# A change to a kernel

A Trainium2 kernel in raw Bass. Each change is traced through the code before it is run; then its result is given, and at the end why.

## The inputs

From the reference program:

~~~python
D_MODEL = 1024
BATCH = 1
SEQ = 512
DEPTH = 1
N_MIXERS = 2
RMS_EPS = 1e-6
DN_HEAD_DIM = 128
DN_HEADS = D_MODEL // DN_HEAD_DIM
DN_WIDTH = DN_HEADS * DN_HEAD_DIM
DN_CONV = 4
DN_CHUNK = 64
DN_IN = 4 * DN_WIDTH + 2 * DN_HEADS
SWA_HEAD_DIM = 64
SWA_HEADS = D_MODEL // SWA_HEAD_DIM
SWA_KV_HEADS = SWA_HEADS // 8
SWA_GROUP = SWA_HEADS // SWA_KV_HEADS
SWA_QKV = (SWA_HEADS + 2 * SWA_KV_HEADS) * SWA_HEAD_DIM
WINDOW = 128
SWA_BLOCK = WINDOW
NUM_BUCKETS = 32
MAX_DISTANCE = 128
D_FF = 4 * D_MODEL
N_DN_LAYERS = (DEPTH + N_MIXERS - 1) // N_MIXERS
N_SWA_LAYERS = DEPTH // N_MIXERS
NSA_HEADS = 8
NSA_KV_GROUPS = 2
NSA_HPG = NSA_HEADS // NSA_KV_GROUPS
NSA_HEAD_DIM = 64
NSA_WIDTH = NSA_HEADS * NSA_HEAD_DIM
NSA_KV_WIDTH = NSA_KV_GROUPS * NSA_HEAD_DIM
CMP_BLOCK = 32
CMP_STRIDE = 16
CMP_HIDDEN = 128
SLC_BLOCK = 64
SLC_TOPK = 16
WINDOW_2 = 512
N_BRANCH = 3
FORCED_SCORE = 1.0e4
MLA_HEADS = 8
MLA_NOPE_DIM = 64
MLA_ROPE_DIM = 32
MLA_V_DIM = 64
Q_BLOCK = 128
def setup_inputs(seed=0):
    out = dict(first_inputs(seed))
    for name, value in second_inputs(seed + 1).items():
        if name != "x":
            out[name + "_2"] = value
    return out
def setup_inputs(seed=0):
    import zlib
    import numpy as np
    out = dict(_drawn_inputs(seed))
    spreads = {}
    factors = {'norm_mix': 2.87,
     'norm_mlp': 3.322,
     'norm_final': 3.005,
     'dn_norm_w': 4.762,
     'ada_b_2': 8.0,
     'norm_g_2': 8.0,
     'cmp_pos_2': 8.0,
     'cmp_k_w1_2': 7.184,
     'cmp_k_w2_2': 6.742,
     'q_norm_g_2': 8.0,
     'w_q_up_2': 3.256,
     'kv_norm_g_2': 8.0,
     'final_norm_g_2': 2.818}
    for name, (base, spread) in spreads.items():
        noise = np.random.default_rng([zlib.crc32(name.encode()), seed]).standard_normal(out[name].shape)
        drawn = base * np.exp(spread * noise) if base else spread * noise
        out[name] = __import__('jax').numpy.asarray(drawn.astype(out[name].dtype))
    for name, factor in factors.items():
        out[name] = (out[name] * factor).astype(out[name].dtype)
    return out
~~~

## The kernel

This version passes the check below. Parts that the changes do not touch are left out, as marked.

~~~python
from contextlib import ExitStack
import numpy as np
import concourse.bass as bass
from concourse import mybir
P = 128
D = 1024
T = 512
KT = D // P
CH = T // P
H = 8
FF = 4 * D
QUARTERS = FF // D
EPS = 1e-6
RING = 4
# ... lines 15 to 19 left out
U_TWO = U_MLP + 2 * KT * QUARTERS
QH, DK = 8, 64
MN, MR = 64, 32
MD = MN + MR
CMP_BLOCK, CMP_STRIDE, CMP_HID = 32, 16, 128
NC = T // CMP_STRIDE - CMP_BLOCK // CMP_STRIDE + 1
NCP = 32
QW = QH * DK
# ... lines 28 to 31 left out
AT_CKV = AT_CQ + 256
AT_KR = AT_CKV + P
AT_ZM = AT_KR + MR
# ... lines 35 to 41 stand in the diff
MAGIC = 1.5 * 2.0 ** 23
LEVELS = [1, 2, 4, 8, 16, 32, 64]
NL = len(LEVELS)
def side_by_side(parts):
    cols, at, blocks = {}, 0, []
    for name, block in parts.items():
        cols[name] = (at, at + block.shape[1])
# ... lines 49 to 64 left out
def shape_constants_2():
# ... lines 66 to 69 left out
    seen = (blk * CMP_STRIDE + CMP_BLOCK - 1 <= t) & (blk < NC)
    parts["cmp_neg"] = np.where(seen, 0.0, NEG).reshape(P, -1)
    parts["cmp_one"] = (seen * 1.0).reshape(P, -1)
    for name, rows, first, width in (("rot", P, 0, 64), ("rot_m", P, 64, 32)):
# ... lines 74 to 79 left out
    for name, first, width in (("freq", 0, 64), ("freq_m", 64, 32)):
        half = width // 2
        inv = np.float32(10000.0) ** (-np.arange(half, dtype=np.float32) / np.float32(half))
# ... lines 83 to 91 left out
def build(nc, A, out, const_cols, const2_cols):
    F32, F32R = mybir.dt.float32, mybir.dt.float32r
    ALU, ACT, AX = mybir.AluOpType, mybir.ActivationFunctionType, mybir.AxisListType
    ctx = ExitStack()
    with ctx:
# ... lines 97 to 105 left out
        xT = sb("xT", [P, KT, T])
        hhi = sb("hhi", [P, KT, T], F32R)
        hlo = sb("hlo", [P, KT, T], F32R)
        stage = sb("stage", [P, RING, KT, P])
        whi = sb("whi", [P, RING, KT, P], F32R)
        wlo = sb("wlo", [P, RING, KT, P], F32R)
# ... lines 112 to 114 left out
        K = {n: const[:, a:b] for n, (a, b) in const_cols.items()}
        vec = sb("vec", [P, NVEC])
        mod = sb("mod", [P, 4 * KT])
# ... lines 118 to 141 left out
        cols = [sb(f"cols{b}", [P, 12, CH]) for b in range(2)]
        low = sb("low", [P, CH, P])
# ... lines 144 to 149 left out
        inv = sb("inv", [P, CH, P])
# ... lines 151 to 171 left out
        K2 = {n: const2[:, a:b] for n, (a, b) in const2_cols.items()}
# ... lines 173 to 177 left out
        table = sb("table", [P, 4, T])
        cn = sb("cn", [P, 3, T])
        krT_at = place[0]
        krT = sb("krT", [P, T])
        identb, negb = sb("identb", [P, P], BF16), sb("negb", [P, P], BF16)
# ... lines 183 to 191 left out
        amax = sb("amax", [P, 8])
        aneg = sb("aneg", [P, 8])
        asum = sb("asum", [P, 8])
        ainv = sb("ainv", [P, 8])
# ... lines 196 to 213 left out
        o_nsa = sb("o_nsa", [P, CH, QW])
        qm = sb("qm", [P, 2, T])
        km = sb("km", [P, 2, T])
# ... lines 217 to 220 left out
        prob = sb("prob", [P, 2, T])
        probT = sb("probT", [P, 2, T])
        v_mla = sb("v_mla", [P, CH, QW])
        wq = sb("wq", [P, 2, 2, MD])
        wk = sb("wk", [P, 2, MN])
        wv = sb("wv", [P, QH, DK])
        gated = sb("gated", [P, 2, T])
        o_mla = at("o_mla", [P, CH, QW], F32, kT2_at)
        qraw = at("qraw", [P, 2, T], F32, q2T_at)
        qcos, qsin = (at(n, [P, T], F32, q2T_at + (2 + b) * T * 4) for b, n in enumerate(("qcos", "qsin")))
# ... lines 231 to 248 left out
        ps = ctx.enter_context(nc.psum_tensor("ps", [P, 8, T], F32))
        U = [ps[:, 0, :], ps[:, 1, :]]
        s = {}
        for name in """const_in x_in vec_in vec_tr vec_col xtr xev out_done
            w_hi w_lo w_used u_free
            n_sq n_stat n_sqrt n_rstd n_h n_hi n_lo
            ba_ev ba_tr ba_col gate_in gate_act gate_dve gate_ps gate_ready half_ready
            conv0 conv1 tanh seq_ready ztanh z_ready dz_in g_col dps dexp dmask sqs ss_ps norm_dve norm_act
# ... lines 257 to 263 stand in the diff
        w_in = [sem(f"w_in{r}") for r in range(RING)]
        w1_in = [sem(f"w1_in{b}") for b in range(2)]
        wq_in = [sem(f"wq_in{b}") for b in range(2)]
        tiles = range(KT)
        STEPS = {
# ... lines 269 to 281 stand in the diff
            "dve": ["mod", "mod gain 1", "mod gain 2", "var 1", "var 2", "inv 2"]
                   + ["h 0"] + [f"{what} {k - d}" for k in range(1, KT) for what, d in (("h", 0), ("norm low", 1))]
                   + [f"norm low {KT - 1}", "inv 1"] + [f"x normed {k}" for k in tiles]
                   + ["bf16"] + [f"table {n}" for n in range(9)] + ["positions", "post gate", "post vs", "post vw", "window k",
                      "gates", "inv cq", "cq 0", "cq 1", "sin kr", "post kr", "window v", "inv ckv", "ckv",
# ... lines 287 to 294 stand in the diff
            return STEPS[who].index(name) + 1
        def lane(who):
            count = [0]
            def done(ins, name):
                assert STEPS[who][count[0]] == name, (who, STEPS[who][count[0]], name)
                count[0] += 1
                ins.then_inc(s[who + "_steps"], 1)
            return done
        def after(eng, who, name):
            eng.wait_ge(s[who + "_steps"], step_count(who, name))
# ... lines 305 to 318 left out
        w_out2_T = A["w_out_2"][0].rearrange("(k p) c -> p k c", p=P)
        SCALE, SCALE_M = DK ** -0.5, MD ** -0.5
# ... lines 321 to 323 left out
            return t.rearrange("p (q h n) -> p q h n", q=CH, n=NCP)
        def windows(t, w):
            v = t.rearrange("p (n l) -> p n l", l=CMP_STRIDE)
# ... lines 327 to 332 stand in the diff
            for c in range(CH):
                sp.dma_start(xn[:, c, :], A["x"][0, c * P:(c + 1) * P, :]).then_inc(s["x_in"], 16)
                if c == 0:
                    sp.dma_start(const[:, :], A["consts"]).then_inc(s["const_in"], 16)
            for name, r in VEC_ROWS.items():
                src = A[name]
                if len(src.shape) == 2:
                    src = src.rearrange("a c -> (a c)")
                sp.dma_start(rows[VEC_AT[name]:VEC_AT[name] + r, 0, :],
                             src.rearrange("(r p) -> r p", p=P)).then_inc(s["vec_in"], 16)
            for tap in range(4):
                sp.dma_start(rows[tap * 24:(tap + 1) * 24, 1, :],
# ... lines 345 to 354 stand in the diff
            load(3, 3, w_in_T[:, :, 2 * D:2 * D + P])
            with sp.Fori(0, H - 1) as h:
                for j, (sec, ahead) in enumerate(((Q, 1), (KK_, 1), (ZZ, 0), (VV, 1))):
                    load(h * 4 + 4 + j, j, w_in_T[:, :, bass.ds((h + ahead) * P + sec * D, P)])
# ... lines 359 to 361 left out
            sp.wait_ge(s["w_used"], U_OUT + 1)
            ada_T = A["ada_w_2"][0].rearrange("(k p) c -> p k c", p=P)
            def mod_rows(kk):
                sp.wait_ge(s["mod_done"], kk * 3 + 3)
# ... lines 366 to 376 left out
            sp.wait_ge(s["w_used"], U_TWO)
# ... lines 378 to 385 left out
            for a, name in enumerate(TWO):
                n = U_TWO + a
                if name[0] == "q":
                    m = int(name[1])
                    sp.wait_ge(s["w_lo"], n - RING + 1)
                    for half in range(2):
                        c = m * DK + half * 4 * DK
                        sp.dma_start(stage[:, n % RING, :, half * DK:(half + 1) * DK], w_in2_T[:, :, c:c + DK])\
                            .then_inc(w_in[n % RING], 16)
# ... lines 395 to 397 left out
                if a == 4:
                    after(sp, "dve", f"x normed {KT - 1}")
                    for w, name1 in enumerate(("k", "v")):
                        for half in range(2):
                            sp.dma_start(w1[w][half * DK:(half + 1) * DK],
                                         A[f"cmp_{name1}_w1_2"][0].rearrange("(l d) h -> d l h", d=DK)).then_inc(w1_in[w], 16)
# ... lines 404 to 409 left out
            sp.dma_start(wv[:, :, :], kv_up[:, :, MN:]).then_inc(s["wv_in"], 16)
            def latent_weights(h, par, wait=True):
                if wait:
                    sp.wait_ge(s["p_ps"], h - 1)
                sp.dma_start(wq[:, par], q_up[bass.ds(h, 1)].rearrange("h p k c -> p (h k) c")).then_inc(wq_in[par], 16)
                sp.dma_start(wk[:, par], k_up[bass.ds(h, 1), :, 0:MN].rearrange("h r c -> r (h c)")).then_inc(wq_in[par], 16)
            latent_weights(0, 0, False)
# ... lines 417 to 429 stand in the diff
                    sp.dma_start(out[c * P:(c + 1) * P, half * 512:(half + 1) * 512],
                                 y[:, c, half * 512:(half + 1) * 512]).then_inc(s["out_done"], 16)
# ... lines 432 to 444 stand in the diff
                act.activation(sqn[:, k % 2], xT[:, k], ACT.Square).then_inc(s["n_sq"], 1)
            def norm_rest(m):
                act.wait_ge(s["n_stat"], (m + 1) * KT)
                act.activation(rs[:, :], ps[:, 2, :], ACT.Sqrt, bias=K["eps"][:, 0:1]).then_inc(s["n_sqrt"], 1)
            def norm_hi(m):
                for k in range(KT):
                    act.wait_ge(s["n_h"], m * KT + k + 1)
                    act.activation(hhi[:, k], hf[:, k % 2], ACT.Copy).then_inc(s["n_hi"], 1)
            act.wait_ge(s["const_in"], 16)
            for k in range(KT):
                act.wait_ge(s["xtr"], k + 1)
                act.activation(xT[:, k], ps[:, 3 + k % 4, :], ACT.Copy).then_inc(s["xev"], 1)
# ... lines 457 to 464 left out
            def tap0(h, seq):
# ... lines 466 to 469 left out
                act.activation(acc[:, :], ps[:, (0, 1, 1)[seq], :], ACT.Copy,
                               scale=convw[:, 9 + seq, bass.ds(h, 1)]).then_inc(s["conv0"], 1)
# ... lines 472 to 474 left out
            def squares(h, w, src):
# ... lines 476 to 527 left out
            def head(h, par, last):
                first = known(h, 0)
# ... lines 530 to 636 left out
            for a, name in enumerate(TWO):
                act.wait_ge(s["w_used"], U_TWO + a + 1)
                src = ps[:, (U_TWO + a) % 2, :]
# ... lines 640 to 672 left out
                if name == "q2":
                    after(act, "pe", "hidden v")
                    done(act.activation(hid[:, 1, 0], ps[:, 5, 0:2 * NCP].rearrange("p (g n) -> p g n", g=2),
                                        ACT.Tanh, scale=0.5), "tanh v")
            after(act, "dve", "less max")
# ... lines 678 to 700 stand in the diff
                act.wait_ge(s["at_done"], j * 32 + 1)
                for par in range(2):
                    act.activation(qh[:, par:par + 1], q2T[:, bass.ds(j * 2 + par, 1), :], ACT.Copy)\
                        .then_inc(s["q_staged"], 1)
                def between(i):
                    if i % 8 == 1 and i > 1:
                        u = i // 8 - 1
                        act.wait_ge(s["w_used"], j * 4 + U_Z + u + 1)
                        if u:
                            act.wait_ge(s["z_done"], j * 4 + u)
# ... lines 711 to 730 stand in the diff
                done(act.activation(osqr[:, m % 2], xT[:, m], ACT.Square), f"out squares {m}")
            after(act, "pe", f"out sums {KT - 1}")
            done(act.activation(ors[:, :], ps[:, 2, :], ACT.Sqrt, bias=K["eps"][:, 0:1]), "out root")
            for k in range(KT):
                after(act, "pe", f"back {k}")
                done(act.activation(y[:, :, k * P:(k + 1) * P], ps[:, 4 + k % 2, :].rearrange("p (c i) -> p c i", c=CH),
# ... lines 737 to 745 stand in the diff
            split_lo(2, 2, BA_N)
            for k in range(KT):
                pool.wait_ge(s["n_hi"], k + 1)
                pool.tensor_tensor(hlo[:, k], hf[:, k % 2], hhi[:, k], ALU.subtract).then_inc(s["n_lo"], 1)
# ... lines 750 to 761 left out
                pool.tensor_tensor(gd[:, :, :], bc_mid(K[("after", "upto")[w]], CH), bc(gcol[:, :], P), ALU.mult)\
# ... lines 763 to 818 left out
            for a, name in enumerate(TWO):
# ... lines 820 to 825 left out
                if name in ROPE:
# ... lines 827 to 833 left out
                        after(pool, "dve", "cq 1")
                    done(pool.tensor_tensor(rcos[:, r % 2], raw[:, AUX.index(name) % 3],
                                            table[:, 3 if name == "kr" else 1], ALU.mult), f"cos {name}")
# ... lines 837 to 854 stand in the diff
            dve.tensor_copy(vec[:, :], ps[:, 7, 0:NVEC]).then_inc(s["vec_col"], 1)
            dve.tensor_copy(convw[:, :, :], ps[:, 7, P:P + 96].rearrange("p (a h) -> p a h", h=H))\
                .then_inc(s["vec_col"], 1)
# ... lines 858 to 869 left out
            def tap(h, seq, t):
                u = h * 3 + seq
                dve.wait_ge(s["conv0"], u + 1) if t == 1 else dve.wait_ge(s["conv1"], u * 3 + t - 1)
                dve.scalar_tensor_tensor(out=acc[:, t:T], in0=ps[:, (0, 1, 1)[seq], 0:T - t],
                                         scalar=convw[:, (3 - t) * 3 + seq, bass.ds(h, 1)], in1=acc[:, t:T],
                                         op0=ALU.mult, op1=ALU.add).then_inc(s["conv1"], 1)
# ... lines 876 to 971 left out
                dve.tensor_tensor(inv[:, :, :], bc_mid(K["ident"], CH), lev[:, 0], ALU.subtract)\
                    .then_inc(s["inv_ready"], 1)
                dve.wait_ge(s["inv_ps"], h + 1)
                dve.tensor_tensor(invT[:, :, :], bc_mid(K["ident"], CH),
                                  ps[:, 4, :].rearrange("p (c i) -> p c i", c=CH), ALU.subtract)\
# ... lines 977 to 1140 left out
            dve.tensor_copy(identb[:, :], K["ident"])
# ... lines 1142 to 1166 left out
            def window(w, src):
# ... lines 1168 to 1170 left out
                for g in range(2):
                    for half in range(2):
                        r, cut = slice(g * DK, (g + 1) * DK), slice(half * CMP_STRIDE, (half + 1) * CMP_STRIDE)
                        ins = dve.tensor_tensor(xb[r, cut, g, 0:NC], windows(src[r, :], half),
# ... lines 1175 to 1193 left out
            def rotated(name, dst, last):
# ... lines 1195 to 1231 left out
            for g in range(2):
                for h in range(4):
                    r = slice(h * NCP, (h + 1) * NCP)
                    ins = dve.tensor_scalar(vbd[r, g, h], ps[r, 6, 2 * NCP + g * DK:2 * NCP + (g + 1) * DK], 0.5, None,
# ... lines 1236 to 1247 left out
            for g in range(2):
                for c in range(CH):
                    ins = dve.scalar_tensor_tensor(out=by_head(csc[:, g])[:, c], in0=by_head(ps[:, 4 + g, :])[:, c],
# ... lines 1251 to 1258 left out
            done(dve.tensor_reduce(csm[:, 1], scores, AX.X, ALU.add), "sum")
            after(dve, "dve", "sum")
            for g in range(2):
                ins = dve.tensor_tensor(by_head(csc[:, g]), by_head(csc[:, g]), seen_by("cmp_one"), ALU.mult)
# ... lines 1263 to 1266 left out
            done(dve.tensor_tensor(csm[:, 3].rearrange("p (g q h) -> p g q h", g=2, q=CH),
                                   csm[:, 2].rearrange("p (g q h) -> p g q h", g=2, q=CH),
                                   gate2[:, :, :].rearrange("p q (g h b) -> p g q h b", g=2, b=3)[:, :, :, :, 0], ALU.mult),
                 "coef")
            after(dve, "dve", "coef")
# ... lines 1272 to 1290 stand in the diff
                        dve.reciprocal(ainv[:, k % 4:k % 4 + 1], asum[:, k % 2:k % 2 + 1]).then_inc(s["at_inv"], 1)
                        dve.wait_ge(s["at_inv"], n + 1)
                        weigh(k)
                    if i >= 3:
                        k, n = i - 3, first + i - 3
                        dve.wait_ge(s["at_o"], n + 1)
                        dve.wait_ge(s["at_done"], n + 1)
                        combine(k, n)
            dve.memset(acoef[:, :], 0.0).then_inc(s["at_done"], 1)
            with dve.Fori(0, 2) as j:
                def between(i):
                    if i % 8 == 2 and i > 2:
                        u = i // 8 - 1
                        dve.wait_ge(s["z_th"], j * 4 + u + 1)
                        dve.scalar_tensor_tensor(out=zs2[:, bass.ds(j * 4 + u, 1), :], in0=zth[:, :].unsqueeze(1),
                                                 scalar=1.0, in1=ps[:, u % 2:u % 2 + 1, :],
                                                 op0=ALU.add, op1=ALU.mult).then_inc(s["z_done"], 1)
                def weigh(k):
                    pair, g, b, c = k // 16, k // 8 % 2, k // 4 % 2, slice(k % 4, k % 4 + 1)
                    dve.tensor_tensor(acoef[:, c], ainv[:, c],
                                      gate2[:, k % 4, bass.ds(j * 6 + (pair * 3 + g * 12 + 1 + b), 1)],
                                      ALU.mult).then_inc(s["at_coef"], 1)
                def combine(k, n):
                    dve.wait_ge(s["at_coef"], n + 1)
                    o = o_nsa[:, k % 4, bass.ds(j * 2 * DK + (k // 16 * DK + k // 8 % 2 * 256), DK)]
# ... lines 1316 to 1345 stand in the diff
            done(dve.reciprocal(orr[:, :], ors[:, :]), "out inv")
            after(dve, "dve", "out inv")
            for k in range(KT):
                if k >= 2:
                    after(dve, "pe", f"back {k - 2}")
                done(dve.scalar_tensor_tensor(out=onorm[:, k % 2], in0=xT[:, k], scalar=V["final_norm_g_2"][:, k:k + 1],
# ... lines 1352 to 1365 stand in the diff
            def unit(*a, **kw):
                for _ in unit_parts(*a, **kw):
                    pass
            pe.wait_ge(s["const_in"], 16)
            ident = K["ident"]
# ... lines 1371 to 1386 left out
            pe.transpose(ps[:, 7, P:P + 96], rows[0:96, 1, :], ident[0:96, 0:96]).then_inc(s["vec_tr"], 1)
# ... lines 1388 to 1437 left out
            def head(h, par, last):
# ... lines 1439 to 1451 left out
                stream = fillers()
# ... lines 1453 to 1455 left out
                first = known(h, 0)
# ... lines 1457 to 1581 left out
            def aux(name):
# ... lines 1583 to 1588 left out
                bank, src = ps[:, 2 + x % 2, :], raw[:, x % 3]
# ... lines 1590 to 1661 left out
            done(mm, "block turned")
            after(pe, "act", "block turned")
            for g in range(2):
                for c in range(CH):
# ... lines 1666 to 1684 stand in the diff
                        if k >= 2:
                            pe.wait_ge(s["at_tev"], n - 1)
                        for c in range(qt + 1):
                            mm = pe.transpose(ps[:, 5 + k % 2, c * P:(c + 1) * P], prob[:, k % 2, c * P:(c + 1) * P], ident)
                        mm.then_inc(s["at_t"], 1)
                        fill(1)
                    if i >= 3:
                        k, n, qt = i - 3, first + i - 3, (i - 3) % 4
                        pe.wait_ge(s["at_tev"], n + 1)
                        pe.wait_ge(s["at_done"], n + 1)
                        for c in range(qt + 1):
                            mm = pe.matmul(ps[:, 7, 0:DK], probT[:, k % 2, c * P:(c + 1) * P], v_of(k, c),
                                           start=(c == 0), stop=(c == qt))
                        mm.then_inc(s["at_o"], 1)
# ... lines 1699 to 1702 left out
            with pe.Fori(0, 2) as j:
                def z_units():
                    for u in range(4):
                        if u >= 2:
                            pe.wait_ge(s["z_done"], j * 4 + u - 1)
                        yield from unit_parts(j * 4 + U_Z + u, u, hhi, hlo)
                pe.wait_ge(s["q_staged"], j * 2 + 2)
                attend(j * 32, 32, lambda i: qh[group(i), i // 16, i % 4 * P:(i % 4 + 1) * P],
                       lambda i: kT2[i // 4 % 2][group(i), 0:(i % 4 + 1) * P],
# ... lines 1712 to 1717 stand in the diff
                               start=True, stop=True)
# ... lines 1719 to 1750 stand in the diff
                    done(pe.matmul(ps[:, 2, :], K["mean"], osqr[:, (m - 1) % 2], start=(m == 1), stop=False),
                         f"out sums {m - 1}")
            after(pe, "act", f"out squares {KT - 1}")
# ... lines 1754 to 1765 left out
def kernel(**inputs):
# ... lines 1767 to 1770 left out
    def give(name, a):
        arrays[name] = a
        A[name] = nc.dram_tensor(name, a.shape, mybir.dt.from_np(a.dtype), kind="ExternalInput").ap()
    for name in _INS:
        give(name, np.ascontiguousarray(inputs[name]))
    consts, cols = shape_constants()
# ... lines 1777 to 1783 left out
~~~

## The check

Each version is built for the chip and then run in the instruction-level simulator with its race detector on. The run must end, and the outputs must be finite and agree with the reference within bounds. A version can fail by a data race, a semaphore race, a deadlock, NaN or inf, wrong values, a read of memory that it has not written, or a refusal by the build. The simulator fills memory that was never written with NaN and refuses most reads of bytes that still belong to an earlier tile. The race detector takes semaphore waits and drains, with what follows from them, as order. Queue order serves between TensorE's matmuls and transposes, except in the row-tile case below; on another engine it does not order a compute instruction's write after an earlier compute instruction's read, whatever the distance. It also counts as data races, when nothing orders them, two engines on one PSUM bank and 32-partition quadrant, reads included; two matmuls from different row tiles of one tiling mode into one bank and quadrant; and two Pool instructions in which different Q7 cores both read or both write the same 16 partitions, the cores being counted from each operand's start partition. A wait on an engine's compute instruction covers its earlier compute instructions. Most reads of SBUF or PSUM bytes last written under another tensor's name are refused, padding included.

## Change 1, to the kernel above

~~~diff
--- before.py
+++ after.py
@@ -35,7 +35,8 @@
 TWO = ["kc", "vc", "gate", "vs", "vw", "cq0", "cq1", "ckv", "kr", "ks", "kw", "q0", "q1", "q2", "q3"]
 U_Z = U_TWO + len(TWO)
 U_OUT2 = U_Z + KT
-UNITS = U_OUT2 + KT
+KH = KT // 2
+UNITS = U_OUT2 + 2 * KT
 AUX = ["gate", "vs", "vw", "kr", "ks", "kw", "q0", "q1", "q2", "q3"]
 ROPE = ["kr", "ks", "kw", "q0", "q1", "q2", "q3"]
 TWO_PI = 6.28125, 0.0019350051879882812, 3.0199159819567e-07
@@ -257,7 +258,7 @@
             kk_ps kn_ps low_ready attn_ready kside lev_ready inv_ps inv_ready q_zero q_ps q_ev r_ps vn_ps vb_ready
             mod_c mod_in mod_done c2_in pos_in cpos_in w2_in wv_in
             act_steps dve_steps pool_steps pe_steps
-            z_th z_done q_staged at_s at_max at_neg at_exp at_t at_tev at_o at_inv at_coef at_done
+            z_th z_done xa_done q_staged at_s at_max at_neg at_exp at_t at_tev at_o at_inv at_coef at_done
             p_ps p_ev p_rot p_cos p_sin p_q
             w_ps w_ev mlp_relu mlp_f mlp_hi mlp_lo v_ps v_ev st_ps st_ready o_ps o1_ps o1_ev o_ready o_stat o_act o_scaled o_tr g_f g_hi g_lo res""".split():
             s[name] = sem(name)
@@ -269,13 +270,14 @@
             "pe": ["modulation"] + [f"square sums {k}" for k in tiles] + ["positions turned"]
                   + ["aux gate", "aux vs", "aux vw", "sum cq", "hidden k", "aux kr", "sum ckv", "aux ks", "aux kw", "aux q0",
                      "hidden v", "aux q1", "aux q2", "aux q3", "second layer", "rotate kc", "block scores", "block turned",
-                     "block values", "latent values"] + [f"turned {k}" for k in tiles]
+                     "block values"] + [f"turned {k}" for k in range(KH)] + ["latent values"]
+                  + [f"turned {k}" for k in range(KH, KT)]
                   + [f"out sums {k}" for k in tiles] + [f"back {k}" for k in tiles],
             "act": [f"squares {k}" for k in tiles] + ["root 2", "root 1"] + [f"h high {k}" for k in tiles]
                    + ["ev kc", "ev vc", "ev gate", "ev vs", "ev vw", "gate tanh", "ev cq0", "tables", "ev cq1", "square cq0",
                       "square cq1", "ev ckv", "ev kr", "square ckv", "ev ks", "root cq", "ev kw", "root ckv", "tanh k",
-                      "ev q0", "ev q1", "ev q2", "tanh v", "ev q3", "block exp", "block turned", "latent values"]
-                   + [f"mix high {k}" for k in tiles] + [f"out squares {k}" for k in tiles] + ["out root"]
+                      "ev q0", "ev q1", "ev q2", "tanh v", "ev q3", "block exp", "block turned"] + [f"mix high {k}" for k in range(KH)] + ["latent values"]
+                   + [f"mix high {k}" for k in range(KH, KT)] + [f"out squares {k}" for k in tiles] + ["out root"]
                    + [f"out rows {k}" for k in tiles],
             "pool": ["window zero", "block zero"]
                     + [f"cos {n}" for n in ROPE] + [f"mix low {k}" for k in tiles],
@@ -287,8 +289,8 @@
                       "sin ks", "post ks", "sin kw", "post kw", "hidden k", "sin q0", "post q0", "sin q1", "post q1",
                       "sin q2", "post q2", "hidden v", "hidden v 4", "sin q3", "post q3", "kc", "block values",
                       "kc cos", "kc sin", "kc rotated", "scaled", "max", "less max", "sum",
-                      "seen", "sum inv", "coef", "probs", "block out", "rotated keys"]
-                   + [f"mixed {k}" for k in tiles] + [f"x {k}" for k in tiles] + ["out inv"] + [f"y {k}" for k in tiles],
+                      "seen", "sum inv", "coef", "probs", "block out"] + [f"mixed {k}" for k in range(KH)] + ["rotated keys"]
+                   + [f"mixed {k}" for k in range(KH, KT)] + [f"x {k}" for k in tiles] + ["out inv"] + [f"y {k}" for k in tiles],
         }
         assert all(len(set(v)) == len(v) for v in STEPS.values())
         def step_count(who, name):
@@ -327,6 +329,17 @@
             return v[:, w:w + NC, :].rearrange("p n l -> p l n")
         def level_halves(block, lv, odd):
             return block.rearrange("p (b o l) -> p b o l", o=2, l=lv)[:, :, odd, :]
+        TURNS = [("q", 0), ("k", 0), ("rot", 0)]
+        for i in range(16):
+            TURNS.append(("s", i))
+            if i < 12 and i % 4 == 0:
+                TURNS += [("q", i // 4 + 1), ("k", i // 4 + 1)]
+            if i < 12 and i % 4 == 1:
+                TURNS.append(("rot", i // 4 + 1))
+        def turn_bank(what, i):
+            return 2 + TURNS.index((what, i)) % 3
+        def score_bank(i):
+            return 2 + i % 3
         block = ctx.enter_context(nc.Block())
         @block.sync
         def _(sp):
@@ -345,10 +358,10 @@
                              A["dn_conv_w"][0, tap].rearrange("(r p) -> r p", p=P)).then_inc(s["vec_in"], 16)
             sp.dma_start(dtb[:, 0, :], A["dn_dt_bias"].broadcast_to([P, H])).then_inc(s["gate_in"], 16)
             sp.dma_start(dtb[:, 1, :], A["dn_a_log"].broadcast_to([P, H])).then_inc(s["gate_in"], 16)
-            def load(n, slot, src, cols=P):
+            def load(n, slot, src, cols=P, ks=KT):
                 if not isinstance(n, int) or n >= RING:
                     sp.wait_ge(s["w_lo"], n - RING + 1)
-                sp.dma_start(stage[:, slot, :, 0:cols], src).then_inc(w_in[slot], 16)
+                sp.dma_start(stage[:, slot, 0:ks, 0:cols], src).then_inc(w_in[slot], 16)
             load(0, 0, w_in_T[:, :, 0:P])
             load(1, 1, w_in_T[:, :, D:D + P])
             load(2, 2, w_in_T[:, :, FN - BA_LEAD:FN + 16], BA_N)
@@ -417,13 +430,16 @@
             latent_weights(1, 1, False)
             for m in range(4):
                 load(U_Z + 4 + m, (U_Z + m) % RING, w_in2_T[:, :, AT_ZM + m * P:AT_ZM + (m + 1) * P])
-            for m in range(RING):
-                load(U_OUT2 + m, (U_OUT2 + m) % RING, w_out2_T[:, :, m * P:(m + 1) * P])
-            with sp.Fori(1, QH // 2) as j:
-                latent_weights(j * 2, 0)
-                latent_weights(j * 2 + 1, 1)
-            for m in range(RING, KT):
-                load(U_OUT2 + m, (U_OUT2 + m) % RING, w_out2_T[:, :, m * P:(m + 1) * P])
+            def out_tile(u):
+                m, k0 = u % KT, u // KT * KH
+                load(U_OUT2 + u, u % RING, w_out2_T[:, k0:k0 + KH, m * P:(m + 1) * P], ks=KH)
+            for u in range(2 * RING):
+                out_tile(u)
+            for h in range(2, QH):
+                latent_weights(h, h % 2)
+                out_tile(6 + h)
+            out_tile(2 * KT - 2)
+            out_tile(2 * KT - 1)
             for half in range(2):
                 after(sp, "act", f"out rows {half * 4 + 3}")
                 for c in range(CH):
@@ -432,13 +448,13 @@
             sp.wait_ge(s["out_done"], 16 * 2 * CH)
         @block.scalar
         def _(act):
-            def split_hi(n, slot, cols=P, halves=0):
+            def split_hi(n, slot, cols=P, halves=0, ks=KT):
                 if isinstance(n, int) and n >= U_TWO + TWO.index("q0"):
                     halves = 16
                 act.wait_ge(w_in[slot], (n - slot) * (16 // RING) + 16 + halves)
                 if not isinstance(n, int) or n >= RING:
                     act.wait_ge(s["w_used"], n - RING + 1)
-                act.activation(whi[:, slot, :, 0:cols], stage[:, slot, :, 0:cols], ACT.Copy).then_inc(s["w_hi"], 1)
+                act.activation(whi[:, slot, 0:ks, 0:cols], stage[:, slot, 0:ks, 0:cols], ACT.Copy).then_inc(s["w_hi"], 1)
             def norm_squares(m, k):
                 if m * KT + k >= 2:
                     act.wait_ge(s["n_stat"], m * KT + k - 1)
@@ -678,23 +694,23 @@
             done(act.activation(csc[:, :, :], csc[:, :, :], ACT.Exp), "block exp")
             after(act, "pe", "block turned")
             done(act.activation(cpT[:, :, :], ps[:, 6:8, :], ACT.Copy), "block turned")
-            def soft(i, n, exp_scale, keys):
+            def soft(i, n, exp_scale, keys, bank):
                 act.wait_ge(s["at_neg"], n + 1)
                 if i >= 2:
                     act.wait_ge(s["at_t"], n - 1)
                     act.wait_ge(s["at_inv"], n - 1)
-                act.activation(prob[:, i % 2, 0:keys], ps[:, 2 + i % 3, 0:keys], ACT.Exp, scale=exp_scale,
+                act.activation(prob[:, i % 2, 0:keys], ps[:, bank, 0:keys], ACT.Exp, scale=exp_scale,
                                bias=aneg[:, i % 2:i % 2 + 1], accum_out=asum[:, i % 2:i % 2 + 1]).then_inc(s["at_exp"], 1)
             def turned(i, n, keys):
                 act.wait_ge(s["at_t"], n + 1)
                 if i >= 2:
                     act.wait_ge(s["at_o"], n - 1)
                 act.activation(probT[:, i % 2, 0:keys], ps[:, 5 + i % 2, 0:keys], ACT.Copy).then_inc(s["at_tev"], 1)
-            def attend(first, count, exp_scale, between=lambda i: None):
+            def attend(first, count, exp_scale, between, bank_of=score_bank):
                 for i in range(count + 2):
                     between(i)
                     if i < count:
-                        soft(i, first + i, exp_scale, (i % 4 + 1) * P)
+                        soft(i, first + i, exp_scale, (i % 4 + 1) * P, bank_of(i))
                     if i >= 2:
                         turned(i - 2, first + i - 2, ((i - 2) % 4 + 1) * P)
             with act.Fori(0, 2) as j:
@@ -711,20 +727,33 @@
                         act.activation(zth[:, :], ps[:, u % 2, :], ACT.Tanh, scale=0.5).then_inc(s["z_th"], 1)
                         split_hi(j * 4 + U_Z + RING + u, u, halves=16)
                 attend(j * 32, 32, SCALE, between)
+            def mix_high(k):
+                after(act, "dve", f"mixed {k}")
+                done(act.activation(hhi[:, k], gated[:, k % 2], ACT.Copy), f"mix high {k}")
+            for k in range(KH):
+                mix_high(k)
             after(act, "pe", "latent values")
             done(act.activation(v_mla[:, :, :], ps[:, 0:4, :], ACT.Copy), "latent values")
-            with act.Fori(0, QH // 2) as j:
-                for par in range(2):
-                    act.wait_ge(s["p_ps"], j * 2 + par + 1)
-                    act.activation(qraw[0:MD, par], ps[0:MD, 2 + par, :], ACT.Copy)
-                    act.activation(km[0:MN, par], ps[0:MN, par, :], ACT.Copy).then_inc(s["p_ev"], 1)
-                attend(j * 8 + 64, 8, SCALE_M)
-            for k in range(KT):
-                after(act, "dve", f"mixed {k}")
-                done(act.activation(hhi[:, k], gated[:, k % 2], ACT.Copy), f"mix high {k}")
+            with act.Fori(0, 2) as j:
+                def projected(hh):
+                    act.wait_ge(s["p_ps"], j * 4 + hh + 1)
+                    if hh >= 2:
+                        act.wait_ge(s["p_q"], j * 4 + hh - 1)
+                    act.activation(qraw[0:MD, hh % 2], ps[0:MD, turn_bank("q", hh), :], ACT.Copy)
+                    act.activation(km[0:MN, hh % 2], ps[0:MN, turn_bank("k", hh), :], ACT.Copy).then_inc(s["p_ev"], 1)
+                def between(i):
+                    if i % 4 == 1 and i < 12:
+                        projected(i // 4 + 1)
+                    if i % 4 == 1 and i > 4:
+                        u = (i - 5) // 4
+                        split_hi(j * 4 + U_OUT2 + RING + u, u, halves=16, ks=KH)
+                projected(0)
+                attend(j * 16 + 64, 16, SCALE_M, between, lambda i: turn_bank("s", i))
+            for k in range(KH, KT):
+                mix_high(k)
             for m in range(KT):
                 if m < KT - RING:
-                    split_hi(U_OUT2 + m + RING, (U_OUT2 + m) % RING)
+                    split_hi(U_OUT2 + KT + m + RING, m % RING, ks=KH)
                 after(act, "dve", f"x {m}")
                 if m >= 2:
                     after(act, "pe", f"out sums {m - 2}")
@@ -737,9 +766,9 @@
                                     ACT.Copy), f"out rows {k}")
         @block.gpsimd
         def _(pool):
-            def split_lo(n, slot, cols=P):
+            def split_lo(n, slot, cols=P, ks=KT):
                 pool.wait_ge(s["w_hi"], n + 1)
-                pool.tensor_tensor(wlo[:, slot, :, 0:cols], stage[:, slot, :, 0:cols], whi[:, slot, :, 0:cols],
+                pool.tensor_tensor(wlo[:, slot, 0:ks, 0:cols], stage[:, slot, 0:ks, 0:cols], whi[:, slot, 0:ks, 0:cols],
                                    ALU.subtract).then_inc(s["w_lo"], 1)
             split_lo(0, 0)
             split_lo(1, 1)
@@ -837,18 +866,25 @@
             with pool.Fori(0, 2) as j:
                 for u in range(4):
                     split_lo(j * 4 + U_Z + RING + u, u)
-            with pool.Fori(0, QH // 2) as j:
-                for par in range(2):
-                    pool.wait_ge(s["p_ev"], j * 2 + par + 1)
-                    if par:
-                        pool.wait_ge(s["p_q"], j * 2 + 1)
-                    pool.tensor_tensor(qcos[0:MD, :], qraw[0:MD, par], table[0:MD, 3], ALU.mult).then_inc(s["p_cos"], 1)
-                    pool.wait_ge(s["p_cos"], j * 2 + par + 1)
-            for k in range(KT):
+            def mix_low(k):
                 after(pool, "act", f"mix high {k}")
                 done(pool.tensor_tensor(hlo[:, k], gated[:, k % 2], hhi[:, k], ALU.subtract), f"mix low {k}")
+            for k in range(KH):
+                mix_low(k)
+            with pool.Fori(0, 2) as j:
+                for hh in range(4):
+                    pool.wait_ge(s["p_ev"], j * 4 + hh + 1)
+                    if hh:
+                        pool.wait_ge(s["p_q"], j * 4 + hh)
+                    pool.tensor_tensor(qcos[0:MD, :], qraw[0:MD, hh % 2], table[0:MD, 3], ALU.mult).then_inc(s["p_cos"], 1)
+                    pool.wait_ge(s["p_cos"], j * 4 + hh + 1)
+                    if hh:
+                        split_lo(j * 4 + U_OUT2 + RING + hh - 1, hh - 1, ks=KH)
+                split_lo(j * 4 + U_OUT2 + RING + 3, 3, ks=KH)
+            for k in range(KH, KT):
+                mix_low(k)
             for m in range(KT - RING):
-                split_lo(U_OUT2 + m + RING, (U_OUT2 + m) % RING)
+                split_lo(U_OUT2 + KT + m + RING, m % RING, ks=KH)
         @block.vector
         def _(dve):
             dve.wait_ge(s["vec_tr"], 1)
@@ -1272,19 +1308,19 @@
             done(dve.tensor_tensor(scores, scores, bc(csm[:, 3], NCP), ALU.mult), "probs")
             after(dve, "pe", "block values")
             done(dve.tensor_copy(o_nsa[:, :, :], ps[:, 2:6, :]), "block out")
-            def most(i, n, exp_scale, keys):
+            def most(i, n, exp_scale, keys, bank):
                 dve.wait_ge(s["at_s"], n + 1)
                 if i >= 2:
                     dve.wait_ge(s["at_exp"], n - 1)
                 c = slice(i % 2, i % 2 + 1)
-                dve.tensor_reduce(amax[:, c], ps[:, 2 + i % 3, 0:keys], AX.X, ALU.max).then_inc(s["at_max"], 1)
+                dve.tensor_reduce(amax[:, c], ps[:, bank, 0:keys], AX.X, ALU.max).then_inc(s["at_max"], 1)
                 dve.wait_ge(s["at_max"], n + 1)
                 dve.tensor_scalar(aneg[:, c], amax[:, c], -exp_scale, None, ALU.mult).then_inc(s["at_neg"], 1)
-            def attend(first, count, exp_scale, weigh, combine, between=lambda i: None):
+            def attend(first, count, exp_scale, weigh, combine, between, bank_of=score_bank):
                 for i in range(count + 3):
                     between(i)
                     if i < count:
-                        most(i, first + i, exp_scale, (i % 4 + 1) * P)
+                        most(i, first + i, exp_scale, (i % 4 + 1) * P, bank_of(i))
                     if 1 <= i <= count:
                         k, n = i - 1, first + i - 1
                         dve.wait_ge(s["at_exp"], n + 1)
@@ -1316,30 +1352,46 @@
                     dve.scalar_tensor_tensor(out=o, in0=ps[:, 7, 0:DK], scalar=acoef[:, k % 4:k % 4 + 1], in1=o,
                                              op0=ALU.mult, op1=ALU.add).then_inc(s["at_done"], 1)
                 attend(j * 32, 32, SCALE, weigh, combine, between)
-            for par in range(2):
-                ins = dve.tensor_copy(km[MN:MD, par], krT[MN:MD, :])
-            done(ins, "rotated keys")
-            with dve.Fori(0, QH // 2) as j:
-                for par in range(2):
-                    if par:
-                        dve.wait_ge(s["p_q"], j * 2 + 1)
-                    dve.wait_ge(s["p_rot"], j * 2 + par + 1)
-                    dve.tensor_tensor(qsin[0:MD, :], ps[0:MD, 5 + par, :], table[0:MD, 2], ALU.mult).then_inc(s["p_sin"], 1)
-                    dve.wait_ge(s["p_sin"], j * 2 + par + 1)
-                    dve.wait_ge(s["p_cos"], j * 2 + par + 1)
-                    dve.tensor_tensor(qm[0:MD, par], qcos[0:MD, :], qsin[0:MD, :], ALU.add).then_inc(s["p_q"], 1)
-                def combine_m(k, n):
-                    dve.tensor_scalar(o_mla[:, k % 4, bass.ds(j * 2 * DK + k // 4 * DK, DK)], ps[:, 7, 0:DK],
-                                      ainv[:, k % 4:k % 4 + 1], None, ALU.mult).then_inc(s["at_done"], 1)
-                attend(j * 8 + 64, 8, SCALE_M, lambda k: None, combine_m)
-            for k in range(KT):
+            def mix(k):
                 after(dve, "pe", f"turned {k}")
                 if k >= 2:
                     after(dve, "pool", f"mix low {k - 2}")
                 done(dve.scalar_tensor_tensor(out=gated[:, k % 2], in0=ps[:, 2 + k % 4, :], scalar=0.5, in1=zs2[:, k],
                                               op0=ALU.mult, op1=ALU.mult), f"mixed {k}")
+            for k in range(KH):
+                mix(k)
+            for par in range(2):
+                ins = dve.tensor_copy(km[MN:MD, par], krT[MN:MD, :])
+            done(ins, "rotated keys")
+            with dve.Fori(0, 2) as j:
+                def rotate(hh):
+                    if hh:
+                        dve.wait_ge(s["p_q"], j * 4 + hh)
+                    dve.wait_ge(s["p_rot"], j * 4 + hh + 1)
+                    dve.tensor_tensor(qsin[0:MD, :], ps[0:MD, turn_bank("rot", hh), :], table[0:MD, 2], ALU.mult)\
+                        .then_inc(s["p_sin"], 1)
+                    dve.wait_ge(s["p_sin"], j * 4 + hh + 1)
+                    dve.wait_ge(s["p_cos"], j * 4 + hh + 1)
+                    dve.tensor_tensor(qm[0:MD, hh % 2], qcos[0:MD, :], qsin[0:MD, :], ALU.add).then_inc(s["p_q"], 1)
+                def between_m(i):
+                    if i % 4 == 2 and i < 12:
+                        rotate(i // 4 + 1)
+                    if i % 4 == 1 and i > 4:
+                        u = (i - 5) // 4
+                        dve.wait_ge(s["w_used"], j * 4 + U_OUT2 + u + 1)
+                        x_u = xT[:, bass.ds(j * 4 + u, 1), :]
+                        dve.scalar_tensor_tensor(out=x_u, in0=ps[:, u % 2:u % 2 + 1, :],
+                                                 scalar=mod[:, bass.ds(j * 4 + (2 * KT + u), 1)],
+                                                 in1=x_u, op0=ALU.mult, op1=ALU.add).then_inc(s["xa_done"], 1)
+                def combine_m(k, n):
+                    dve.tensor_scalar(o_mla[:, k % 4, bass.ds(j * 4 * DK + k // 4 * DK, DK)], ps[:, 7, 0:DK],
+                                      ainv[:, k % 4:k % 4 + 1], None, ALU.mult).then_inc(s["at_done"], 1)
+                rotate(0)
+                attend(j * 16 + 64, 16, SCALE_M, lambda k: None, combine_m, between_m, lambda i: turn_bank("s", i))
+            for k in range(KH, KT):
+                mix(k)
             for m in range(KT):
-                dve.wait_ge(s["w_used"], U_OUT2 + m + 1)
+                dve.wait_ge(s["w_used"], U_OUT2 + KT + m + 1)
                 done(dve.scalar_tensor_tensor(out=xT[:, m], in0=ps[:, m % 2, :], scalar=mod[:, 2 * KT + m:2 * KT + m + 1],
                                               in1=xT[:, m], op0=ALU.mult, op1=ALU.add), f"x {m}")
             after(dve, "act", "out root")
@@ -1352,14 +1404,14 @@
                                               in1=orr[:, :], op0=ALU.mult, op1=ALU.mult), f"y {k}")
         @block.tensor
         def _(pe):
-            def unit_parts(n, slot, hi, lo, width=P, ready=None):
+            def unit_parts(n, slot, hi, lo, width=P, ready=None, ks=range(KT)):
                 pe.wait_ge(s["w_lo"], n + 1)
                 bank = ps[0:width, slot % 2, :]
-                todo = [(k, w, x) for k in range(KT) for w, x in ((whi, hi), (whi, lo), (wlo, hi))]
+                todo = [(k, w, x) for k in ks for w, x in ((whi, hi), (whi, lo), (wlo, hi))]
                 for i, (k, w, x) in enumerate(todo):
                     if ready is not None and i % 3 == 0:
                         ready(k)
-                    mm = pe.matmul(bank, w[:, slot, k, 0:width], x[:, k], start=(i == 0), stop=(i == len(todo) - 1))
+                    mm = pe.matmul(bank, w[:, slot, k - ks[0], 0:width], x[:, k], start=(i == 0), stop=(i == len(todo) - 1))
                     if i == len(todo) - 1:
                         mm.then_inc(s["w_used"], 1)
                     yield
@@ -1666,19 +1718,22 @@
                     mm = pe.matmul(ps[:, 2 + c, g * 256:(g + 1) * 256], cpT[:, g, c * P:(c + 1) * P],
                                    vbd[:, g].rearrange("p h d -> p (h d)"), start=True, stop=True)
             done(mm, "block values")
-            def attend(first, count, q_of, k_of, v_of, stream=None):
+            def attend(first, count, q_of, k_of, v_of, stream, bank_of=score_bank, bank_free=None, between=lambda i: None):
                 def fill(n):
-                    if stream:
-                        for _ in range(n):
-                            next(stream, None)
+                    for _ in range(n):
+                        next(stream, None)
                 for i in range(count + 3):
                     if i < count:
                         n, qt = first + i, i % 4
-                        if i >= 3:
+                        if bank_free:
+                            bank_free(i)
+                        elif i >= 3:
                             pe.wait_ge(s["at_exp"], n - 2)
-                        pe.matmul(ps[:, 2 + i % 3, 0:(qt + 1) * P], q_of(i), k_of(i), start=True, stop=False)
-                        pe.matmul(ps[:, 2 + i % 3, qt * P:(qt + 1) * P], identb[:, :], negb[:, :], start=False, stop=True)                            .then_inc(s["at_s"], 1)
+                        bank = bank_of(i)
+                        pe.matmul(ps[:, bank, 0:(qt + 1) * P], q_of(i), k_of(i), start=True, stop=False)
+                        pe.matmul(ps[:, bank, qt * P:(qt + 1) * P], identb[:, :], negb[:, :], start=False, stop=True)                            .then_inc(s["at_s"], 1)
                         fill(3 if i % 2 else 2)
+                        between(i)
                     if 2 <= i < count + 2:
                         k, n, qt = i - 2, first + i - 2, (i - 2) % 4
                         pe.wait_ge(s["at_exp"], n + 1)
@@ -1712,6 +1767,17 @@
                        lambda i, c: v2[i // 4 % 2][:, c, group(i)], z_units())
                 pe.wait_ge(s["z_done"], j * 4 + 4)
             pe.wait_ge(s["at_done"], 65)
+            def turn_mixed(k):
+                if k >= 4:
+                    after(pe, "dve", f"mixed {k - 4}")
+                o = (o_nsa, o_mla)[k // 4]
+                for c in range(CH):
+                    mm = pe.transpose(ps[:, 2 + k % 4, c * P:(c + 1) * P], o[:, c, k % 4 * P:(k % 4 + 1) * P], ident)
+                done(mm, f"turned {k}")
+            for k in range(KH):
+                turn_mixed(k)
+            for k in range(2):
+                after(pe, "dve", f"mixed {k}")
             pe.wait_ge(s["wv_in"], 16)
             for c in range(CH):
                 mm = pe.matmul(ps[:, c, :], cn[:, 2, c * P:(c + 1) * P], wv[:, :, :].rearrange("p h d -> p (h d)"),
@@ -1719,32 +1785,66 @@
             done(mm, "latent values")
             after(pe, "act", "latent values")
             after(pe, "dve", "rotated keys")
-            with pe.Fori(0, QH // 2) as j:
-                pe.wait_ge(s["at_done"], j * 8 + 65)
-                for par in range(2):
-                    pe.wait_ge(wq_in[par], j * 32 + 32)
+            with pe.Fori(0, 2) as j:
+                def out_units():
+                    for u in range(4):
+                        if u >= 2:
+                            pe.wait_ge(s["xa_done"], j * 4 + u - 1)
+                        yield from unit_parts(j * 4 + U_OUT2 + u, u, hhi, hlo, ks=range(KH),
+                                              ready=(lambda k: after(pe, "pool", f"mix low {k}")) if u == 0 else None)
+                def bank_free(what, i):
+                    t = TURNS.index((what, i)) - 3
+                    if t >= 0:
+                        kind, e = TURNS[t]
+                        if kind == "s":
+                            pe.wait_ge(s["at_exp"], j * 16 + 64 + e + 1)
+                        else:
+                            pe.wait_ge(s["p_sin" if kind == "rot" else "p_ev"], j * 4 + e + 1)
+                def project(hh):
+                    par = hh % 2
+                    pe.wait_ge(wq_in[par], j * 64 + hh // 2 * 32 + 32)
+                    bank_free("q", hh)
                     for k in range(2):
-                        pe.matmul(ps[0:MD, 2 + par, :], wq[:, par, k], cn[:, k], start=(k == 0), stop=(k == 1))
-                    pe.matmul(ps[0:MN, par, :], wk[:, par], cn[:, 2], start=True, stop=True).then_inc(s["p_ps"], 1)
-                for par in range(2):
-                    pe.wait_ge(s["p_ev"], j * 2 + par + 1)
-                    pe.matmul(ps[0:MD, 5 + par, :], K2["rot_m"][0:MD, 0:MD], qraw[0:MD, par], start=True, stop=True)                        .then_inc(s["p_rot"], 1)
-                pe.wait_ge(s["p_q"], j * 2 + 2)
-                attend(j * 8 + 64, 8, lambda i: qm[0:MD, i // 4, i % 4 * P:(i % 4 + 1) * P],
-                       lambda i: km[0:MD, i // 4, 0:(i % 4 + 1) * P],
-                       lambda i, c: v_mla[:, c, bass.ds(j * 2 * DK + i // 4 * DK, DK)])
+                        pe.matmul(ps[0:MD, turn_bank("q", hh), :], wq[:, par, k], cn[:, k], start=(k == 0), stop=(k == 1))
+                    bank_free("k", hh)
+                    pe.matmul(ps[0:MN, turn_bank("k", hh), :], wk[:, par], cn[:, 2], start=True, stop=True)\
+                        .then_inc(s["p_ps"], 1)
+                def swap(hh):
+                    pe.wait_ge(s["p_ev"], j * 4 + hh + 1)
+                    bank_free("rot", hh)
+                    pe.matmul(ps[0:MD, turn_bank("rot", hh), :], K2["rot_m"][0:MD, 0:MD], qraw[0:MD, hh % 2],
+                              start=True, stop=True).then_inc(s["p_rot"], 1)
+                def between(i):
+                    if i < 12 and i % 4 == 0:
+                        project(i // 4 + 1)
+                    if i < 12 and i % 4 == 1:
+                        swap(i // 4 + 1)
+                def scores_free(i):
+                    bank_free("s", i)
+                    if i % 4 == 0:
+                        pe.wait_ge(s["p_q"], j * 4 + i // 4 + 1)
+                stream = out_units()
+                pe.wait_ge(s["at_done"], j * 16 + 65)
+                project(0)
+                for _ in range(6):
+                    next(stream, None)
+                swap(0)
+                for _ in range(6):
+                    next(stream, None)
+                attend(j * 16 + 64, 16, lambda i: qm[0:MD, i // 4 % 2, i % 4 * P:(i % 4 + 1) * P],
+                       lambda i: km[0:MD, i // 4 % 2, 0:(i % 4 + 1) * P],
+                       lambda i, c: v_mla[:, c, bass.ds(j * 4 * DK + i // 4 * DK, DK)], stream,
+                       lambda i: turn_bank("s", i), scores_free, between)
+                for _ in range(48):
+                    next(stream, None)
+                pe.wait_ge(s["xa_done"], j * 4 + 4)
             pe.wait_ge(s["at_done"], 97)
-            for k in range(KT):
-                if k >= 4:
-                    after(pe, "dve", f"mixed {k - 4}")
-                o = (o_nsa, o_mla)[k // 4]
-                for c in range(CH):
-                    mm = pe.transpose(ps[:, 2 + k % 4, c * P:(c + 1) * P], o[:, c, k % 4 * P:(k % 4 + 1) * P], ident)
-                done(mm, f"turned {k}")
+            for k in range(KH, KT):
+                turn_mixed(k)
             for m in range(KT):
                 if m >= 2:
                     after(pe, "dve", f"x {m - 2}")
-                unit(U_OUT2 + m, (U_OUT2 + m) % RING, hhi, hlo,
+                unit(U_OUT2 + KT + m, m % RING, hhi, hlo, ks=range(KH, KT),
                      ready=(lambda k: after(pe, "pool", f"mix low {k}")) if m == 0 else None)
                 if m:
                     after(pe, "act", f"out squares {m - 1}")
~~~

### Trace

1. The diff, hunk by hunk.
- `KH = 4`, and `UNITS` grows by 8: each output tile becomes two half-K units.
- New semaphore `xa_done`. STEPS reorder "turned", "mix high", "mixed" around "latent values" and "rotated keys".
- `TURNS`/`turn_bank`: banks 2 to 4 rotate over q, k, rot and score outputs of the latent attention.
- SP: `load` gains `ks`; 16 half loads into `stage[:, slot, 0:4]`, interleaved with `latent_weights`.
- ACT: `split_hi` gains `ks`; `soft` takes a bank; mix high 0-3 come early; the head loop becomes two trips of four heads.
- Pool: `split_lo` gains `ks`; mix low 0-3 early; qcos and splits interleaved.
- DVE: mix 0-3 early; `rotate`, and `between_m` with the first-half residual into `xT`, incrementing `xa_done`.
- PE: `unit_parts` gains `ks`; `attend` gains `bank_free` and `between`; `out_units` streams half units through banks 0 and 1, waiting on `xa_done`.

2. Names and step lists. PE issues turned 0-3, latent values, turned 4-7, which matches its list. ACT issues mix high 0-3, latent values, mix high 4-7; DVE issues mixed 0-3, rotated keys, mixed 4-7. Both match. The asserts in `done` hold for these.

3. Early mixing. Does an early write to `hhi` overtake the z units that read it? PE ends the z loop with `pe.wait_ge(s["z_done"], j * 4 + 4)`, then turns. ACT writes `hhi[:, k]` after "mixed k", which follows "turned k". That is semaphore order, so the write is safe. `gated[:, k % 2]` is reused after `mix low {k - 2}`. Latent values writes banks 0-3 after mixed 0 and 1, which read banks 2 and 3; banks 0 and 1 were last read under `z_done`. Banks 4 and 5, read by mixed 2 and 3, are covered by `after(pe, "dve", "rotated keys")`, a later DVE instruction.

4. Half loads. Units `U_OUT2`..`+3` are still split in the z loop with the full `ks=KT`, while their loads fill only `0:KH`. Is the upper half unwritten? Earlier full loads wrote the same ring slots of `stage`, under that name, so it holds stale finite values, and the half units index `k - ks[0]`, 0 to 3, only. Closed. SP tile 7 waits for `w_lo` at `U_OUT2 + 4`, which the z-loop pool splits reach without the latent loop.

5. TURNS order: q0 0, k0 1, rot0 2, s0 3, q1 4, k1 5, s1 6, rot1 7, s2 8, s3 9, s4 10, q2 11, k2 12, s5 13, rot2 14. Banks are 2 + index % 3. PE issues project(0), swap(0), s0, project(1), s1, swap(1), s2, s3, s4, project(2): the same order. Each `bank_free` waits on the reader of the entry three back: q1 waits `p_ev` 1 (k0), k1 waits `p_sin` 1 (rot0), s1 waits `at_exp` 65 (s0), s4 waits `p_sin` 2 (rot1), q2 waits for the exp of s2. The max of a score precedes its exp through `at_neg`, so both readers are covered.

6. Do these waits alone cycle? s4 needs DVE `rotate(1)`, at DVE i = 2, which needs `p_rot` 2 from PE `swap(1)` at PE i = 1. That needs `p_ev` 2 from ACT `projected(1)`, at ACT i = 1 before `soft(1)`, which needs project(1) from PE i = 0. No cycle. ACT's first new `split_hi` is at i = 5 and waits for `w_used` of unit 0, which finishes before `attend`.

7. The stream. A half unit has `todo` of 4 × 3 = 12 matmuls and yields once after each. `next` calls in trip j = 0:
- before `attend`: 6 + 6 = 12, so unit 0 is complete;
- i = 0: `fill(2)`, 14;
- i = 1: `fill(3)`, 17;
- i = 2: `fill(2)` and `fill(1)`, 20;
- i = 3: `fill(3)` and `fill(1)`, 24, so unit 1 is complete;
- i = 4: `fill(2)` makes call 25.
Call 25 resumes `out_units` with u = 2 and issues `pe.wait_ge(s["xa_done"], j * 4 + u - 1)`, that is `xa_done >= 1`. The four lines left out after the value matmul could only bring this forward if they held another fill, since `next` never moves the stream back.

8. Who gives `xa_done` 1? Only DVE `between_m(i)` under `if i % 4 == 1 and i > 4`, first at i = 5 (u = 0). Can DVE reach i = 5 while PE stands in its i = 4 fill? At DVE i = 4: `most(4)` needs `at_s` for s4, issued before the fill, so it passes. The k = 3 reciprocal needs the exp of s3; ACT `soft(3)` needs `at_t` 66, from the k = 1 transposes at PE i = 3, and `at_inv` 66, so it passes. Then `if i >= 3: k = 1, n = 65`: `dve.wait_ge(s["at_o"], n + 1)`, that is `at_o >= 66`.

9. Who gives `at_o` 66? There were 64 increments from the earlier attention; k = 0 at PE i = 3 gives 65; k = 1 belongs to PE i = 4, under `if i >= 3: k, n, qt = i - 3, ...`. In PE's i = 4 body that block follows the score matmuls, `fill(3 if i % 2 else 2)`, `between(i)` and the k = 2 transposes. PE is stopped at the fill. So PE waits for `xa_done` 1, DVE waits for `at_o` 66, and neither can be reached without the other.

10. Could DVE apply the residual earlier by another path? The tail loop `x {m}` carries no `xa_done` increment. Could the z loop's passing pattern show a miscount? There a unit has 24 matmuls, so its third unit begins at call 49. Calls there run 5 by i = 1, then 3 or 4 per trip: 47 after i = 13, 50 in i = 14. DVE gives `z_done` 1 at i = 10. So that loop has slack, while the new loop needs its release one iteration late: PE at i = 4, DVE at i = 5. The printed fills fully determine this and no timing enters.

11. Remaining places. `xT` is updated by DVE in the stream and again in the tail, the second behind later `w_used` waits. `mod[:, 2 * KT + u + 4j]` matches the tail index. `qm[.., hh % 2]` for head 2 is rewritten at DVE i = 6, after exp of score 3 through the waits at i = 4. These give no earlier fault. Operands are legal: DVE reads one PSUM tensor, Pool only SBUF.

12. Weighing. The early mixing, the half tiles and the bank rotation close. The cycle between `xa_done >= 1` on PE and `at_o >= 66` on DVE holds on every schedule in the first trip of the latent loop. The forecast is a hang there, with no printed race ahead of it.

Verdict before the run: it deadlocks (chance of passing: 4 in 100).

### Result

The version deadlocked.

~~~text
DeadlockException: Deadlock detected!
simulate(): machine quiescent with 6 timeline(s) still parked — deadlock:
  Core 0: DVE waits for PE, PE waits for DVE.
  The program has branches, so an instruction said to be still to come may never run.
  Core 0: DVE is stuck at I-5290 (EventSemaphore, just before kernel.py:1387): at_o (Sem179) is 65 and must be >= 66. PE I-9649 (Matmult, kernel.py:1751) adds 1 on each pass of its loop, and PE is stuck in that loop at I-9656; 15 more instructions would add to it.
  Core 0: PE is stuck at I-9656 (RegisterAlu, just before kernel.py:1414): xa_done (Sem171) is 0 and must be >= 1. DVE I-5307 (TensorScalarPtr, kernel.py:1383) would add 1, but comes 5 instructions after I-5290, where DVE is stuck; 3 more instructions would add to it.
  Core 0: ACT is stuck at I-2177 (EventSemaphore, just before kernel.py:702): at_t (Sem177) is 66 and must be >= 67. PE I-9627 (Matmult, kernel.py:1743) adds 1 on each pass of its loop, and PE is stuck in that loop at I-9656; 15 more instructions would add to it.
  Core 0: SP is stuck at I-524 (DMACopy, kernel.py:364): w_lo (Sem109) is 132 and must be >= 133. PL I-2962 (TensorTensor, kernel.py:771) would add 1, but PL is stuck at it; 7 more instructions would add to it.
  Core 0: PL is stuck at I-2962 (TensorTensor, kernel.py:771): w_hi (Sem108) is 132 and must be >= 133. ACT I-2198 (Activation, kernel.py:457) would add 1, but comes 10 instructions after I-2177, where ACT is stuck; 7 more instructions would add to it.
~~~

## Trying a fix

Steps 7 to 9 found it: PE's `xa_done` 0 against 1 is call 25 at i = 4, DVE's `at_o` 65 against 66 is `combine_m(1)`. `between_m` must release one iteration sooner; likewise `xa_done` 2, due at PE i = 7, given at DVE i = 9.

~~~diff
--- before.py
+++ after.py
@@ -1377,6 +1377,6 @@
                     if i % 4 == 2 and i < 12:
                         rotate(i // 4 + 1)
-                    if i % 4 == 1 and i > 4:
-                        u = (i - 5) // 4
+                    if i % 4 == 1 and i < 16:
+                        u = i // 4
                         dve.wait_ge(s["w_used"], j * 4 + U_OUT2 + u + 1)
                         x_u = xT[:, bass.ds(j * 4 + u, 1), :]
~~~

DVE now adds units 0 to 3 at i = 1, 5, 9, 13. PE completes them before `attend` and at i = 3, 7, 10, so no `w_used` wait looks ahead; calls 25 and 37, at PE i = 4 and 7, find `xa_done` 1 and 2 reachable. ACT and Pool splits keep their places and need only finished units. A race hidden behind the hang, in the bank turns or the second trip, is the remaining risk. Chance of passing: 85 in 100.

The patched version passed the check.

The pass confirms that the releases at DVE i = 1, 5, 9 and 13 end the hang, with no race behind it in either trip; the patched version was not run on a chip. It cures the fault, adds no wait and gives up nothing of the change. Three phrases go too far: "must", since fewer `fill` calls could also serve; "likewise", since `xa_done` 2 was late by two iterations, not one; and "need only finished units", since `split_hi` also waits on `w_in[slot]`. The counts at PE i = 7 and 10 also take it that the four left-out lines after the value matmul hold no `fill`.

## Why change 1 failed

The rule comes from the code: a wait is met only by increments that have been made or can still be reached. Before the change the latent loop passed `attend` no stream, and the output units ran after it, so no fill there could wait on DVE. A chip would be harmed: PE and DVE would stop at the same two waits, and the Trainium skill, in "Debugging Trainium Hangs", lists an unsatisfiable set of waits as a cause of hangs.

The trace in hindsight. The forecast of a hang was right, and steps 7 to 9 decided it. Step 7 left open what four left-out lines might add. The message settles it for the stop: DVE had already passed `most(4)`, so score 4 had been issued and PE stopped in the i = 4 fill. ACT's shortfall fits as well, since the k = 2 transposes come after that fill. The passing run raises no objection to the early mixing and the bank rotation that steps 3 and 5 closed.

To carry over. When work is streamed between the iterations of a pipelined loop, count the stream calls up to each wait inside the stream, and check that the engine giving the increment reaches it without needing anything the waiting engine issues after that wait.
